# A change to a kernel

A Trainium2 kernel in Tile. Each change is traced through the code before it is run; then its result is given, and at the end why.

## The inputs

From the reference program:

~~~python
D_MODEL = 1024
BATCH = 1
SEQ = 2048
DEPTH = 1
DEC_BATCH = 8
DEC_SEQ = 8
PAST_LEN = 16384
PAGE_SIZE = 128
D_MIX = D_MODEL
D_A = D_MIX // 2
D_B = D_MIX - D_A
A_HEADS = 4
A_HEAD_DIM = D_A // A_HEADS
A_CONV = 4
A_CHUNK = 128
B_CONV = 31
N_MEM = 256
X_HEADS = 4
X_HEAD_DIM = D_MODEL // X_HEADS
D_FF = 2816
F_CONV = 3
EPS = 1e-6
IN_COLS = 2 * D_A + 2 * A_HEADS + 2 * D_B
kernel_name = "hymba_mlstm_conformer_convffn_step"
~~~

The reference program's inputs, by name, type and shape:

~~~text
x_prompt: float32 [1, 2048, 1024]
x_sample: float32 [8, 8, 1024]
mem_prompt: float32 [1, 256, 1024]
state_mlstm_C: float32 [1, 8, 4, 128, 128]
state_mlstm_n: float32 [1, 8, 4, 128]
state_mlstm_m: float32 [1, 8, 4]
state_mlstm_conv: float32 [1, 8, 3, 512]
state_conv: float32 [1, 8, 30, 512]
state_ffn_conv: float32 [1, 8, 2, 2816]
cache_mem_k: float32 [1, 8, 256, 4, 256]
cache_mem_v: float32 [1, 8, 256, 4, 256]
norm_mix: float32 [1, 1024]
w_in: float32 [1, 1024, 2056]
a_conv_w: float32 [1, 4, 512]
a_conv_b: float32 [1, 512]
a_wq: float32 [1, 4, 128, 128]
a_wk: float32 [1, 4, 128, 128]
a_wv: float32 [1, 4, 128, 128]
a_bi: float32 [1, 4]
a_bf: float32 [1, 4]
a_hnorm: float32 [1, 4, 128]
b_conv_w: float32 [1, 31, 512]
b_conv_b: float32 [1, 512]
b_ln_g: float32 [1, 512]
b_ln_b: float32 [1, 512]
w_out: float32 [1, 1024, 1024]
norm_x: float32 [1, 1024]
norm_mem: float32 [1, 1024]
x_wq: float32 [1, 1024, 1024]
x_wk: float32 [1, 1024, 1024]
x_wv: float32 [1, 1024, 1024]
x_wo: float32 [1, 1024, 1024]
norm_ffn: float32 [1, 1024]
f_wup: float32 [1, 1024, 5632]
f_conv_w: float32 [1, 3, 2816]
f_conv_b: float32 [1, 2816]
f_wdown: float32 [1, 2816, 1024]
norm_final: float32 [1024]
~~~

## The kernel

This version passes the check below. Parts that the changes do not touch are left out, as marked.

~~~python
from contextlib import ExitStack
from itertools import cycle
import concourse.bass as bass
import concourse.tile as tile
from concourse import mybir
from concourse.masks import make_identity
from concourse._compat import with_exitstack
F32 = mybir.dt.float32
F32R = mybir.dt.float32r
I32 = mybir.dt.int32
BF16 = mybir.dt.bfloat16
AF = mybir.ActivationFunctionType
# ... lines 13 to 16 left out
P = 128
D = 1024
KT = D // P
L = 2048
NB, NS = 8, 8
# ... lines 22 to 41 left out
FF = 2816
FT = FF // P
# ... lines 44 to 46 left out
NT = L // P
# ... lines 48 to 50 left out
XT_BUFS = 3
T1_ENG = lambda nc: nc.gpsimd
T4_ENG = lambda nc: nc.gpsimd
DOWN_SET = 4
U_BUFS = 10
UP_GROUPS = [4, 2, 4, 4, 4, 4]
C_BLOCKS = [(0, 0), (4, 0), (8, 0), (12, 1)]
BT = 4
HC = BT * P // 2
HS = S // 2
# ... lines 61 to 63 left out
def trunk_kernel(ctx: ExitStack, tc: tile.TileContext, i: dict, o: list):
    nc = tc.nc
    V, A, G, T, SY = nc.vector, nc.scalar, nc.gpsimd, nc.tensor, nc.sync
    (y_prompt, y_sample, C_p, n_p, m_p, mconv_p, conv_p, fconv_p, memk_p, memv_p,
# ... lines 68 to 83 left out
    def stt(out, in0, s, in1, op0, op1):
        V.scalar_tensor_tensor(out=out, in0=in0, scalar=s, in1=in1, op0=op0, op1=op1)
    def tt(out, a, b, op, eng=None):
        (eng or V).tensor_tensor(out=out, in0=a, in1=b, op=op)
# ... lines 88 to 94 left out
    def rsqrt(y, v):
        sh = list(v.shape)
        e = nhalf[:sh[0]]
        for _ in sh[2:]:
# ... lines 99 to 105 left out
    def mm3(out, w, x, first, last):
        mm(out, w[0], x[0], first, False)
        mm(out, w[0], x[1], False, False)
        mm(out, w[1], x[0], False, last)
# ... lines 110 to 119 left out
    rawp = raws.enter_context(tc.tile_pool(name="rawp", bufs=N_RAW))
    ps = ctx.enter_context(tc.tile_pool(name="ps", bufs=1, space=PSUM))
# ... lines 122 to 125 left out
            return ps.tile([P, 512], F32, name="ps" + tag, tag=tag, bufs=PS_BANKS[tag])
# ... lines 127 to 130 left out
    def vec_cols(name, parts):
        tot = sum(r for _, _, r in parts)
        raw = rawp.tile([P, 512], F32, name="raw", tag="raw")
        off = 0
        for key, ap, r in parts:
            SY.dma_start(raw[off:off + r, :P], ap)
            rows[key] = (name, off)
            off += r
        pt = tps()
        transpose(pt[:, :tot], raw[:tot, :P])
# ... lines 141 to 151 left out
    def load_w(pool, src, width=D, bufs=None, gain=None, eng=None, *, raws):
        out = []
        for c in range(0, width, 512):
            rp, nr = raws
            raw = rp.tile([P, 512], F32, name="raw", tag="raw", bufs=nr)
            SY.dma_start(raw, src[:, c:c + 512])
            w = pool.tile([P, 2, 512], F32R, name="wt", tag="wt", bufs=bufs)
            split(w[:, 0], w[:, 1], raw, gain, eng)
            out.append(w)
        return out
    def norm_tiles(xts, junk, eng=None):
        eng = eng or G
        n = len(xts)
        ss = sm.tile([P, 4], F32, name="ss", tag="ss")
        if any(nt < P for _, nt in xts):
            G.memset(ss, 1.0)
        for j, (t, nt) in enumerate(xts):
            act(junk[:nt], t[:nt], AF.Square, accum=ss[:nt, j:j + 1])
        r = sm.tile([P, 4], F32, name="r", tag="r")
        v = sm.tile([P, 4], F32, name="v", tag="v")
        ts(v[:, :n], ss[:, :n], 1.0 / D, ALU.mult, EPS, ALU.add, eng)
        rsqrt(r[:, :n], v[:, :n])
        return r
    def norm_x(xts, junk, eng=None, scale_eng=None):
        r = norm_tiles(xts, junk, eng)
        for j, (t, nt) in enumerate(xts):
# ... lines 178 to 181 left out
    def make_h(xts, gkey, dst, tps, normed=False):
        if not normed:
            norm_x(xts, dst.rearrange("p z k n -> p (z k n)")[:, :D])
        n = sum(nt for _, nt in xts)
        kk = 1 if gkey or n > 256 else 2
        for k in range(0, KT, kk):
# ... lines 188 to 194 left out
            split(dst[:, 0, k:k + kk, :n], dst[:, 1, k:k + kk, :n], pv, col(gkey, k) if gkey else None)
    def load_x(p_src, s_src, ch):
        out = []
        for j in range(2):
            t = xtp.tile([P, D], F32, name="xt", tag="xt")
            SY.dma_start(t, p_src(2 * ch + j))
            out.append((t, P))
        if ch == 0:
            t = rawp.tile([P, D], F32, name="xs", bufs=1)
            SY.dma_start(t[:S], s_src)
            out.append((t, S))
        return out
    def gemm_k(pt, wts, m0, h, n, k):
        w, c = wts[k][m0 // 512], m0 % 512
        mm3(pt[:, :n], (w[:, 0, c:c + P], w[:, 1, c:c + P]), (h[:, 0, k, :n], h[:, 1, k, :n]), k == 0, k == KT - 1)
# ... lines 210 to 212 left out
    def gemm_tm(pt, a, c0, nt, wts, half):
        for k in range(KT):
            mm3(pt[:nt, :], (a[:, 0, k, c0:c0 + nt], a[:, 1, k, c0:c0 + nt]),
                (wts[k][half][:, 0], wts[k][half][:, 1]),
# ... lines 217 to 221 left out
    def split(hi, lo, src, gain=None, eng=None):
        if gain is None:
            A.copy(hi, src)
            tt(lo, src, f(hi), ALU.subtract, eng)
        else:
            act(hi, src, AF.Copy, scale=gain)
            stt(lo, src, gain, f(hi), ALU.mult, ALU.subtract)
    u_d = [[dram(f"u{c}_{b}", [P, CH]) for b in range(NCH)] for c in range(H)]
    us_d = [dram(f"us{c}", [P, NB, HB + NS]) for c in range(H)]
    to_d = [dram(f"to{t}", [P, H, P if t < NT else S]) for t in range(NT + 1)]
    ax_d = [dram(f"ax{c}", [P, H, CH]) for c in range(NCH)]
    cat_d = [dram(f"cat{t}", [P, KT, P if t < NT else S]) for t in range(NT + 1)]
    x1_d = [dram(f"x1_{t}", [P if t < NT else S, D]) for t in range(NT + 1)]
    x2_d = [dram(f"x2_{t}", [P if t < NT else S, D]) for t in range(NT + 1)]
# ... lines 236 to 245 left out
    for j in range(2):
        SY.dma_start(b8[:, j, :4], i["a_bi"][0].partition_broadcast(P))
        SY.dma_start(b8[:, j, 4:], i["a_bf"][0].partition_broadcast(P))
    wg = keep.tile([P, KT, 16], F32R, name="wg")
    gall = keep.tile([P, NT, 8], F32, name="gall")
    gsm = keep.tile([S, 8], F32, name="gsm")
    axs = keep.tile([P, H, NB, 3 + NS], F32, name="axs")
    def first_loads():
        wgr = xtp.tile([P, KT, 8], F32, name="wgr", tag="xt")
        SY.dma_start(wgr, w_in[:, 1024:1032].rearrange("(k p) g -> p k g", p=P))
        for k in range(KT):
            split(wg[:, k, :8], wg[:, k, 8:], wgr[:, k])
        st = xtp.tile([P, D], F32, name="xt", tag="xt")
        SY.dma_start(st[:24, :DA], i["state_mlstm_conv"][0].rearrange("b j c -> (b j) c"))
        pt = tps()
# ... lines 261 to 265 left out
            st = xtp.tile([P, D], F32, name="xt", tag="xt")
# ... lines 267 to 270 left out
            uh = xtp.tile([P, D], F32, name="xt", tag="xt")
# ... lines 272 to 278 left out
    def ogate_part(ch, xts, h, n):
        pts = [mmps() for _ in range(H)]
        if ch == 0:
            for k in range(KT):
                for c in range(H):
                    gemm_k(pts[c], wo_, c * P, h, n, k)
        for c, pt in enumerate(pts):
# ... lines 286 to 289 left out
            ts(tg[:, :n], tg[:, :n], 1.0, ALU.add, hnh[:, c:c + 1], ALU.mult)
            for j, (_, nt) in enumerate(xts):
                SY.dma_start(to_d[2 * ch + j if nt == P else NT][:, c, :], tg[:, j * P:j * P + nt])
# ... lines 293 to 314 left out
    def gates_tm_part(ch, xts, h, n):
        gT = gTs.pop(ch)
        pt = tps()
        for j, (_, nt) in enumerate(xts):
# ... lines 319 to 321 left out
        tt(gv, b8, pv[:, :, :8], ALU.add)
        tt(gv, gv, pv[:, :, 8:], ALU.add)
        if ch == 0:
            tt(gsm, b8[:S, 0], pt[:S, 32:40], ALU.add)
            tt(gsm, gsm, pt[:S, 40:48], ALU.add)
    def glu_part(ch, xts, h, n):
        for c in range(H):
# ... lines 329 to 336 left out
            stt(hu[:, :n], tg[:, :n], 1.0, hu[:, :n], ALU.add, ALU.mult)
# ... lines 338 to 362 left out
    def fold_qk():
        wT = []
        for j in range(2):
# ... lines 366 to 370 left out
            wT.append(t)
        pt = dcps()
        for hh in range(H):
            c = slice(hh * P, hh * P + P)
# ... lines 375 to 380 left out
    def log_gates(pool, g, nt, w):
# ... lines 382 to 384 left out
        stt(ax, x, -1.0, x, ALU.mult, ALU.max)
        act(e, ax, AF.Exp, scale=-1.0)
        ts(d, e, 2.0, ALU.add)
# ... lines 388 to 391 left out
        for c in (15, 13, 11, 9, 7, 5, 3):
            stt(p_, p_, 1.0 / c, s2, ALU.add, ALU.mult)
        stt(p_, p_, 1.0, e, ALU.add, ALU.mult)
        ts(lf, x, 0.0, ALU.min, eng=G)
        stt(lf, p_, -2.0, lf, ALU.mult, ALU.add)
        return lf
    Fs = mc.tile([P, NT, 4], F32, name="Fs")
    av = mc.tile([P, NT, 4], F32, name="av")
    Mx = mc.tile([P, NT, 4], F32, name="Mx")
    ex = mc.tile([P, 3, NT, 4], F32, name="ex")
    m0q = mc.tile([P, NT + 1, 4], F32, name="m0q")
    mlq = mc.tile([P, NT, 4], F32, name="mlq")
# ... lines 404 to 408 left out
    def decays(t0):
        r = slice(t0, t0 + GB)
# ... lines 411 to 430 left out
        for j in range(GB):
            tt(mlq[:, t0 + j], m0q[:, t0 + j], lastv[:, 1, j], ALU.max)
            tt(m0q[:, t0 + j + 1], mlq[:, t0 + j], lastv[:, 0, j], ALU.add, G)
        tt(Mx[:, r], Mx[:, r], m0q[:, r], ALU.max)
        stt(ex[:, 0, r], Mx[:, r], -1.0, Fs[:, r], ALU.mult, ALU.subtract)
# ... lines 436 to 469 left out
    for ch in range(NCH):
# ... lines 471 to 473 left out
        for part in order:
            if part is not None:
                part(*cur)
                if part is gates_tm_part and 2 * ch + 2 in (GB, NT):
                    decays(2 * ch + 2 - GB)
            elif ch + 1 < NCH:
                nxt = input_part(ch + 1)
        if ch == 0:
            fold_qk()
        cur = nxt
    wa1.close()
    def ln_swish(cvo, nt, c0, cat):
        pt = cvlps()
# ... lines 487 to 494 left out
        ts(vv, mv_[:nt, 1:2], EPS, ALU.add, eng=G)
        rsqrt(y, vv)
        stt(nm, mv_[:nt, 0:1], -1.0, y, ALU.mult, ALU.mult)
# ... lines 498 to 507 left out
        stt(yh[:, :, :nt], th[:, :, :nt], 1.0, yh[:, :, :nt], ALU.add, ALU.mult)
        SY.dma_start(cat[:, H:, :], yh[:, :, :nt])
    def conv_taps(ot, src, c, g, view):
# ... lines 511 to 513 left out
        for j in range(1, g):
            for c0 in range(0, n, CH):
# ... lines 516 to 518 left out
                tt(sd, sd, pr, ALU.add, G)
        for j in range(g, CONV_B):
            stt(view(ot), src(j), col("bcw", j * H + c), view(side_ if j == g else ot), ALU.mult, ALU.add)
    def conv_all(load, nt, src, view, outs, g):
        cvo = []
        for c in range(H):
# ... lines 525 to 528 left out
            cvo.append(ot)
        with tc.high_priority():
            for j, cat in enumerate(outs):
# ... lines 532 to 543 left out
    def conv_sample():
        def bt(x):
            return x[:, :NB * (HB + NS)].rearrange("p (b t) -> p b t", b=NB)
        conv_all(lambda ue, c: SY.dma_start(bt(ue), us_d[c]), S, lambda ue, j, c0: bt(ue)[:, :, j:j + NS],
                 lambda x: x.rearrange("p (b t) -> p b t", b=NB), cat_d[NT:], 8)
# ... lines 549 to 554 left out
    xtp = xw = ctx.enter_context(tc.tile_pool(name="xw", bufs=6, side="right", reuse_waits="tile"))
# ... lines 556 to 563 left out
    def head_tail(pool, nd, nt, w, emt, eng=G):
# ... lines 565 to 567 left out
        stt(ab_, dn, -1.0, dn, ALU.mult, ALU.max)
        tt(ab_, ab_, emt, ALU.max)
        V.reciprocal(rd, ab_)
        for j in range(w):
            for hh in range(H):
                junk = pool.tile([P, P], BF16, name="jk", tag="jk", bufs=1)
                act(junk[:nt], nd[:nt, j, hh, :P], AF.Square, accum=ss[:, j, hh:hh + 1])
        tt(v, ss, rd, ALU.mult, eng)
        tt(v, v, rd, ALU.mult, eng)
        ts(v, v, 1.0 / P, ALU.mult, EPS, ALU.add, eng)
# ... lines 578 to 583 left out
        pt = mlps()
# ... lines 585 to 590 left out
    def conv4(acc, ext, view=lambda x: x):
        for c in range(H):
            act(view(acc[:, c]), ext(c, 0), AF.Identity, scale=col("acw", c), bias=col("acb", c))
        for j in range(1, CONV_A):
            for c in range(H):
                ov = view(acc[:, c])
                stt(ov, ext(c, j), col("acw", j * H + c), ov, ALU.mult, ALU.add)
        for c in range(0, H, 2):
# ... lines 599 to 601 left out
            stt(av_, th, 1.0, av_, ALU.add, ALU.mult)
    QKS = (0.5, 0.5 * P ** -0.5)
    def values_of(v, nt, src):
        pt = mlps()
# ... lines 606 to 609 left out
    def decay(dm, k, q, Mb, a, nt, capt, qi=None):
# ... lines 611 to 613 left out
        for hh in range(H):
            stt(dm[:nt, hh, :nt], pm[:nt, hh * nt:(hh + 1) * nt], a[:, hh:hh + 1], capt, ALU.add, ALU.min)
# ... lines 616 to 619 left out
        pt = mlps()
# ... lines 621 to 624 left out
        pt = mlps()
# ... lines 626 to 629 left out
    def recur(nd, qi, v, dm, kw, t):
        for pr in range(2):
            pn = ndps()
            for z in range(2):
                hh, c = 2 * pr + z, slice(z * 129, z * 129 + 129)
# ... lines 635 to 637 left out
            for z in range(2):
                hh, c = 2 * pr + z, slice(z * 129, z * 129 + 129)
                mm(pk[:, c], kw[:, hh], v[:, hh])
                stt(stt_t[:, hh], stt_t[:, hh], ex[:, 2, t, hh:hh + 1], pk[:, c], ALU.mult, ALU.add)
            A.copy(nd[:, 2 * pr:2 * pr + 2], pn[:, :258].rearrange("p (z e) -> p z e", z=2))
    def sample_mlstm():
        def stile(name, w):
            return smp.tile([P, H, w], F32, name=name + "_s", tag=name)
        with tc.tile_pool(name="smp", bufs=1, reuse_waits="tile") as smp:
# ... lines 647 to 662 left out
            mcv = xtp.tile([P, D], F32, name="xt", tag="xt")
# ... lines 664 to 696 left out
            tt(Mm[:, 4:], F2, Mm[:, :4], ALU.add)
# ... lines 698 to 756 left out
            for hh in range(H):
                stt(n1[:, hh * P:(hh + 1) * P], n0[:, hh * P:(hh + 1) * P], cd[:, hh:hh + 1],
                    pnn[:NB, hh * P:(hh + 1) * P], ALU.mult, ALU.add)
# ... lines 760 to 762 left out
            for hh in range(H):
# ... lines 764 to 777 left out
                for z in range(2):
                    pk = mlps()
                    mm(pk, v[:S, hh, :P], kwb[:S, 4 * z:4 * z + 4].rearrange("p b k -> p (b k)"))
                    for b in range(4):
                        bb = 4 * z + b
                        stt(c0t[:, bb], c0t[:, bb], cdB[:, hh, bb:bb + 1], pk[:, b * P:(b + 1) * P], ALU.mult, ALU.add)
# ... lines 784 to 792 left out
            for pr in range(2):
# ... lines 794 to 797 left out
                tt(nd[:S, 0, 2 * pr:2 * pr + 2], nd[:S, 0, 2 * pr:2 * pr + 2],
                   pn[:S, :258].rearrange("p (z e) -> p z e", z=2), ALU.add)
            head_tail(smp, nd, S, 1, exs[:, 1:2], V)
            for _ in range(TAIL_LAG):
                yield
            head_out(nd[:, 0], S, to_d[NT], cat_d[NT], smp)
    def memory_kv():
        with tc.tile_pool(name="kva", bufs=1, side="right", reuse_waits="tile") as kva:
            xts = []
            for j in range(2):
                t = xtp.tile([P, D], F32, name="xt", tag="xt")
                SY.dma_start(t, i["mem_prompt"][0, j * P:(j + 1) * P, :])
                xts.append((t, P))
# ... lines 811 to 813 left out
            for key, out, scr in (("x_wk", memk_p, mk_d), ("x_wv", memv_p, mv_d)):
                for half in range(2):
                    hs = slice(half * 512, half * 512 + 512)
                    pts = [mmps() for _ in range(2)]
                    for k in range(KT):
                        if k % 4 == 0:
                            yield
                        w = load_w(kva, i[key][0][k * P:(k + 1) * P, hs], 512, 3, raws=(kva, 4),
                                   eng=G if k % KV_POOL == KV_POOL - 1 else V)[0]
                        for j in range(2):
                            c = slice(j * P, j * P + P)
                            mm3(pts[j], (hm[:, 0, k, c], hm[:, 1, k, c]), (w[:, 0], w[:, 1]), k == 0, k == KT - 1)
                    for j in range(2):
                        t = kva.tile([P, 512], F32, name="kvo", tag="kvo", bufs=2)
                        A.copy(t, pts[j])
                        SY.dma_start(out[0, 0, j * P:(j + 1) * P].rearrange("m h d -> m (h d)")[:, hs], t)
                        SY.dma_start(scr[j][:, hs], t)
    def transposed(pool, src, ps_):
        mT = pool.tile([P, 2, KT, M], F32R, name="mT")
        for j in range(2):
            t = pool.tile([P, D], F32, name="row", tag="row", bufs=2)
            SY.dma_start(t, src[j])
            for half in range(2):
                pt = ps_()
                for k in range(4):
                    transpose(pt[:, k * P:(k + 1) * P], t[:, half * 512 + k * P:half * 512 + (k + 1) * P])
                ks, js = slice(4 * half, 4 * half + 4), slice(j * P, j * P + P)
                split(mT[:, 0, ks, js], mT[:, 1, ks, js], pt.rearrange("p (k m) -> p k m", k=4))
        return mT
    def fold_keys(pool, dst, mT, ps_):
        def rows_t(r):
            raw = pool.tile([P, D], F32, name="row", tag="row", bufs=2)
            SY.dma_start(raw, i["x_wq"][0][r * P:(r + 1) * P, :])
            wT = pool.tile([P, 2, D], F32R, name="pair", tag="pair", bufs=2)
            for half in range(2):
                pt = ps_()
                hs = slice(half * 512, half * 512 + 512)
                for k in range(4):
                    transpose(pt[:, k * P:(k + 1) * P], raw[:, half * 512 + k * P:half * 512 + (k + 1) * P])
                split(wT[:, 0, hs], wT[:, 1, hs], pt)
            return wT
        out = []
        nxt = rows_t(0)
        for r in range(KT):
            wT, nxt = nxt, rows_t(r + 1) if r + 1 < KT else None
            out.append([])
            for half in range(2):
                pt = ps_()
                for z in range(2):
                    for kt in range(2):
                        k = 4 * half + 2 * z + kt
                        c = slice(k * P, k * P + P)
                        mm3(pt[:, z * M:(z + 1) * M], (wT[:, 0, c], wT[:, 1, c]),
                            (mT[:, 0, k], mT[:, 1, k]), kt == 0, kt == 1)
                w = dst.tile([P, 2, 512], F32R, name="wt", tag="wt")
                split(w[:, 0], w[:, 1], pt, col("g_x", r))
                out[r].append(w)
        return out
    def fold_values(pool, dst, mT, ps_):
        out = [[None] * 2 for _ in range(KT)]
        for hh in range(H):
            for half in range(2):
                hs = slice(half * 512, half * 512 + 512)
                ws = [load_w(pool, i["x_wo"][0][(2 * hh + kt) * P:(2 * hh + kt + 1) * P, hs], 512, 4,
                             raws=(pool, 2))[0] for kt in range(2)]
                for mt in range(2):
                    pt = ps_()
                    for kt in range(2):
                        c = slice(mt * P, mt * P + P)
                        mm3(pt, (mT[:, 0, 2 * hh + kt, c], mT[:, 1, 2 * hh + kt, c]),
                            (ws[kt][:, 0], ws[kt][:, 1]), kt == 0, kt == 1)
                    w = dst.tile([P, 2, 512], F32R, name="wt", tag="wt")
                    split(w[:, 0], w[:, 1], pt)
                    out[2 * hh + mt][half] = w
        return out
    wos = ExitStack()
    def out_pool(name, k0, k1):
        return wos.enter_context(tc.tile_pool(name=name, bufs=2 * (k1 - k0), side="right", reuse_waits="tile"))
# ... lines 892 to 894 left out
    def out_part(t):
        nt = P if t < NT else S
        raw = xw.tile([P, KT, P], F32, name="craw", tag="xt")
        SY.dma_start(raw[:, :, :nt], cat_d[t])
        ct = ctp.tile([P, 2, KT, P], F32R, name="ct", tag="ct")
        split(ct[:, 0, :, :nt], ct[:, 1, :, :nt], raw[:, :, :nt], eng=G if t < OUT_POOL else V)
        xt = xw.tile([P, D], F32, name="xt", tag="xt")
        SY.dma_start(xt[:nt], xp[t * P:(t + 1) * P, :] if t < NT else xs)
        for half in range(2):
            pt = mmps()
            gemm_tm(pt, ct, 0, nt, wout, half)
            hs = slice(half * 512, half * 512 + 512)
            tt(xt[:nt, hs], xt[:nt, hs], pt[:nt], ALU.add)
# ... lines 908 to 933 left out
    def pre_part(ch, j):
        q, k = st_[ch]
        t, c = 2 * ch + j, slice(j * P, j * P + P)
# ... lines 937 to 945 left out
    def recur_part(ch, j):
        if j == 0:
            nds[ch] = m2.tile([P, 2, H, P + 1], F32, name="nd", tag="nd")
        recur(nds[ch][:, j], *pend.pop(2 * ch + j))
# ... lines 950 to 953 left out
    for ch in range(NCH + 2):
# ... lines 955 to 958 left out
        for j in range(2):
# ... lines 960 to 965 left out
            for _ in range(MLSTM_STEPS):
                next(side, None)
            for _ in range(FOLD_STEPS):
                next(fold, None)
            if ch == NCH + 1 and j == 0:
                for _ in side:
# ... lines 972 to 974 left out
            if ch == NCH + 1 and j == 1:
                out_part(NT)
        if ch == FOLD_AT:
            for _ in fold:
# ... lines 979 to 983 left out
    for _ in side:
        pass
    pt = mlps()
# ... lines 987 to 991 left out
    pt = mlps()
# ... lines 993 to 996 left out
    pt = mlps()
    transpose(pt[:4, :P], n4)
    n4r = xtp.tile([P, D], F32, name="xt", tag="xt")
    V.tensor_copy(n4r[:4, :P], pt[:4, :P])
    SY.dma_start(n_p[0, 0], n4r[:4, :P])
    SY.dma_start(m_p[0], m0q[0:1, NT])
    pt = mlps()
    for c in range(H):
        transpose(pt[:3, c * P:(c + 1) * P], axe[NCH - 1][:, c, CH:CH + 3])
    mcv = xtp.tile([P, D], F32, name="xt", tag="xt")
# ... lines 1007 to 1015 left out
    def rows_in(t):
        nt = P if t < NT else S
        xt = xtp.tile([P, D], F32, name="xt", tag="xt")
        SY.dma_start(xt[:nt], x1_d[t])
        h = hp.tile([P, 2, KT, P], F32R, name="h", tag="h")
        r = norm_tiles([(xt, nt)], h.rearrange("p z k n -> p (z k n)")[:, :D])
        for k in range(0, KT, 4):
# ... lines 1023 to 1025 left out
            split(h[:, 0, k:k + 4, :nt], h[:, 1, k:k + 4, :nt],
# ... lines 1027 to 1030 left out
    def softmax(pt, p, nt, scale, nscale, w=2):
# ... lines 1032 to 1042 left out
    def scores(t, half):
        _, h, r = ins_[t]
        pt = scps()
        gemm_tm(pt, h, 0, P, wf, half)
        p = prp.tile([P, 2, M], F32, name="p", tag="p")
        softmax(pt, p, P, r[:, 1:2], r[:, 2:3])
        probs[t, half] = p
    pTs = {}
    def probs_t(t):
        pTs[t] = pT = op.tile([P, 2, KT, P], F32R, name="pT", tag="pT")
        for half in range(2):
            p = probs.pop((t, half))
# ... lines 1055 to 1057 left out
            ks = slice(4 * half, 4 * half + 4)
            split(pT[:, 0, ks], pT[:, 1, ks], pt.rearrange("p (k t) -> p k t", k=4))
    def out_rows(t):
        xt = ins_.pop(t)[0]
        pT = pTs.pop(t)
        for half in range(2):
            pt = mmps()
            gemm_tm(pt, pT, 0, P, mo, half)
            hs = slice(half * 512, half * 512 + 512)
            tt(xt[:, hs], xt[:, hs], pt, ALU.add)
        SY.dma_start(x2_d[t], xt)
    def sample_attention():
        def row_tile(ap, pool=None):
            if pool is None:
                t = xtp.tile([P, D], F32, name="xt", tag="xt")
            else:
                t = pool.tile([P, D], F32, name="wt", tag="wt", bufs=4)
            SY.dma_start(t, ap)
            return t
        def token_gemm(lhs, src):
            def weights(k0):
                return [row_tile(src[k * P:(k + 1) * P, :], pp) for k in range(k0, k0 + 2)]
            ws = weights(0)
            pt = smps()
            for k0 in range(0, KT, 2):
                yield
                now, ws = ws, weights(k0 + 2) if k0 + 2 < KT else None
# ... lines 1085 to 1088 left out
        xt = xtp.tile([P, D], F32, name="xt", tag="xt")
        for z in range(2):
            SY.dma_start(xt[z * S:(z + 1) * S], x1_d[NT])
        r = norm_tiles([(xt, P)], hp.tile([P, 2, KT, P], F32R, name="h", tag="h").rearrange("p z k n -> p (z k n)")[:, :D])
        h = pp.tile([P, KT, S], F32, name="hs", tag="hs")
        pt = tps()
# ... lines 1095 to 1101 left out
        def only(b, src):
            c = slice(b % 4 * NS, (b % 4 + 1) * NS)
# ... lines 1104 to 1110 left out
        pt = yield from token_gemm(h, i["x_wq"][0])
        qt = pp.tile([P, 512], F32, name="qt", tag="rows", bufs=2)
        act(qt, pt, AF.Copy, scale=r[:, 0:1])
        pt = tps()
# ... lines 1115 to 1118 left out
        def keys(b):
            kts = [row_tile(i["cache_mem_k"][0, b, j * P:(j + 1) * P].rearrange("m h d -> m (h d)")) for j in range(2)]
            kT = [pp.tile([P, 4, M], F32, name="kT", tag="wt", bufs=4) for _ in range(2)]
# ... lines 1122 to 1131 left out
        for b in range(NB):
            yield
            nxt = keys(b + 1) if b + 1 < NB else None
# ... lines 1135 to 1139 left out
            kT = nxt
            if b % 4 == 3:
# ... lines 1142 to 1148 left out
                prs.append(pr)
        ox = pp.tile([P, KT, S], F32, name="ox", tag="hs")
# ... lines 1151 to 1165 left out
        xt = pp.tile([P, 512], F32, name="xts", tag="rows", bufs=2)
        for z in range(2):
            SY.dma_start(xt[z * S:(z + 1) * S], x1_d[NT][:, z * 512:(z + 1) * 512])
        pt = yield from token_gemm(ox, i["x_wo"][0])
        tt(xt, xt, pt, ALU.add)
        for z in range(2):
            SY.dma_start(x2_d[NT][:, z * 512:(z + 1) * 512], xt[z * S:(z + 1) * S])
    with tc.tile_pool(name="fk", bufs=1, reuse_waits="tile") as fk:
        mT = transposed(fk, mk_d, scps)
        wf = fold_keys(fk, wfp, mT, scps)
    for t in range(2 * NCH - 2, NT):
        out_part(t)
    wos.close()
    hp = at1.enter_context(tc.tile_pool(name="hp", bufs=2, reuse_waits="tile"))
    prp = at1.enter_context(tc.tile_pool(name="prp", bufs=4, reuse_waits="tile"))
    at2 = ExitStack()
    mop = at2.enter_context(tc.tile_pool(name="mop", bufs=16, side="right", reuse_waits="tile"))
    ins_[0] = rows_in(0)
    for half in range(2):
        scores(0, half)
    with tc.tile_pool(name="fv", bufs=1, side="right", reuse_waits="tile") as fv:
        mT = transposed(fv, mv_d, mmps)
        mo = fold_values(fv, mop, mT, mmps)
    op = at2.enter_context(tc.tile_pool(name="op", bufs=1, side="right", reuse_waits="tile"))
    pp = at2.enter_context(tc.tile_pool(name="pp", bufs=1, side="right", reuse_waits="tile"))
    side = sample_attention()
    B11, B21, B22, T3, T1, T2, T4 = range(7)
    def utile(n):
        return fe_.tile([P, HC + HS], F32, name="u", tag="u", bufs=U_BUFS)[:, :n]
    def block_input(blk):
        t0, smp = blk
        n = HC + (HS if smp else 0)
        R = [fe_.tile([P, 2, KT // 2, HC + HS], F32R, name=f"R{q}", tag=f"R{q}") for q in range(7)]
        def half(z):
            xts = []
            for tid, r0, nt in [(t0 + 2 * z, 0, P), (t0 + 2 * z + 1, 0, P)] + ([(NT, z * HS, HS)] if smp else []):
                if z == 0 and nt == P:
                    t = xw.tile([P, D], F32, name="xt", tag="xt")
                else:
                    t = fe_.tile([P, D], F32, name="xt", tag="xt", bufs=XT_BUFS)
                SY.dma_start(t[:nt], x2_d[tid][r0:r0 + nt])
                norm_x([(t, nt)], fe_.tile([P, D], BF16, name="junk", tag="junk"), V)
                xts.append((t, nt))
            return xts
        def feature(xts, k):
            pt = tps()
            c = 0
            for t, nt in xts:
                transpose(pt[:, c:c + nt], t[:nt, k * P:(k + 1) * P])
                c += nt
            return pt[:, :n]
        xts, xts1 = half(0), half(1)
        for k in range(KT):
            q, kk = (B11, B21)[k // 4], k % 4
            split(R[q][:, 0, kk, :n], R[q][:, 1, kk, :n], feature(xts, k), col("g_ffn", k))
        xts = xts1
        for k in range(KT // 2):
            def hi(q):
                return R[q][:, 0, k, :n]
            def lo(q):
                return R[q][:, 1, k, :n]
            b12, t1, t2, t3, t4 = [utile(n) for _ in range(5)]
            act(b12, feature(xts, k), AF.Copy, scale=col("g_ffn", k))
            tt(t1, b12, f(hi(B11)), ALU.subtract, T1_ENG(nc))
            tt(t1, t1, f(lo(B11)), ALU.subtract, T1_ENG(nc))
            pt, g = feature(xts, k + 4), col("g_ffn", k + 4)
            split(hi(B22), lo(B22), pt, g)
            stt(t2, pt, g, t1, ALU.mult, ALU.subtract)
            stt(t3, pt, g, b12, ALU.mult, ALU.subtract)
            tt(t4, f(hi(B21)), t2, ALU.subtract, T4_ENG(nc))
            tt(t4, t4, f(lo(B21)), ALU.add, T4_ENG(nc))
            for q, x in ((T3, t3), (T1, t1), (T2, t2), (T4, t4)):
                split(hi(q), lo(q), x)
        return R, n
    for t in range(NT):
        if t + 1 < NT:
            ins_[t + 1] = rows_in(t + 1)
            scores(t + 1, 0)
        probs_t(t)
        if t + 1 < NT:
            scores(t + 1, 1)
        else:
            for _ in side:
# ... lines 1249 to 1255 stand in the diff
    at2.close()
    wtps = [ctx.enter_context(tc.tile_pool(name=f"wtf{z}", bufs=n, side="right", reuse_waits="tile"))
            for z, n in enumerate(WT_BUFS)]
    f2 = ctx.enter_context(tc.tile_pool(name="f2", bufs=2, side="right", reuse_waits="tile"))
    fps = banks("A", "A", "A", "D", "F", "E")
    carry = fe_.tile([P, FT, 2], F32, name="carry")
    G.memset(carry, 0.0)
    fst = fe_.tile([P, FT, 2 * NB], F32, name="fst")
    cy_s = fe_.tile([P, FT, 2 * NB], F32, name="cy_s")
    def sample_state():
        fsr = i["state_ffn_conv"][0].rearrange("b j c -> (b j) c")
        for q0 in range(0, FT, 8):
            nq = min(8, FT - q0)
            t = fe_.tile([P, D], F32, name="xt", tag="xt", bufs=XT_BUFS)
            SY.dma_start(t[:16, :nq * P], fsr[:, q0 * P:(q0 + nq) * P])
            pt = tps()
            for q_ in range(nq):
                transpose(pt[:, q_ * 16:(q_ + 1) * 16], t[:16, q_ * P:(q_ + 1) * P])
            V.tensor_copy(fst[:, q0:q0 + nq], pt[:, :nq * 16].rearrange("p (q j) -> p q j", q=nq))
    wt_turn = cycle([z for z, n in enumerate(WT_BUFS) for _ in range(n)])
    def wtile(shape):
        return wtps[next(wt_turn)].tile(shape, F32R, name="wt", tag="wt")
    def load_pair(src):
        raw = f2.tile([P, KT, 2 * P], F32, name="raw", tag="raw")
        SY.dma_start(raw, src.rearrange("(k p) m -> p k m", p=P))
        a11, a12, a21, a22 = [raw[:, k:k + 4, c:c + P] for c in (0, P) for k in (0, 4)]
        s1, s2, s3, s4 = [f2.tile([P, KT // 2, P], F32, name="s", tag="s", bufs=4) for _ in range(4)]
        tt(s1, a21, a22, ALU.add, G)
        tt(s2, s1, a11, ALU.subtract, G)
        tt(s3, a11, a21, ALU.subtract, G)
        tt(s4, a12, s2, ALU.subtract, G)
        out = []
        for j, x in enumerate((a11, a12, s4, s3, s1, s2, a22)):
            w = wtile([P, 2, KT // 2, P])
            split(w[:, 0], w[:, 1], x, eng=G if j in LO_POOL else V)
            out.append(w)
        return out
    def conv_states(q0, nq):
        for src, dst, nr in ((carry, fconv_p[0, 0], 2), (cy_s, fconv_s[0].rearrange("b j c -> (b j) c"), 2 * NB)):
            pt = tps()
            for q_ in range(nq):
                transpose(pt[:nr, q_ * P:(q_ + 1) * P], src[:, q0 + q_])
            t = f2.tile([P, BT * P + S], F32, name="fo", tag="y")
            V.tensor_copy(t[:nr, :nq * P], pt[:nr, :nq * P])
            SY.dma_start(dst[:, q0 * P:(q0 + nq) * P], t[:nr, :nq * P])
    wup = i["f_wup"][0]
    wdn = i["f_wdown"][0]
    def block_products(ws, R, n):
        def prod(q):
            pt = fps()
            for k in range(KT // 2):
                mm3(pt[:, :n], (ws[q][:, 0, k], ws[q][:, 1, k]), (R[q][:, 0, k, :n], R[q][:, 1, k, :n]),
                    k == 0, k == KT // 2 - 1)
            return pt[:, :n]
        c1, u2, u3 = [utile(n) for _ in range(3)]
        A.copy(c1, prod(B11))
        yield 0, 0, c1, prod(B21), None
        p3, p7, p5 = prod(B22), prod(T3), prod(T1)
        tt(u2, c1, prod(T2), ALU.add)
        tt(u3, u2, p7, ALU.add)
        tt(u2, u2, p5, ALU.add)
        yield 1, 1, u3, p5, c1
        yield 0, 1, u2, p3, u2
        yield 1, 0, u3, prod(T4), u3
# ... lines 1320 to 1326 stand in the diff
        ys = []
        for tid, nt in tiles:
            yt = xw.tile([P, D], F32, name="yt", tag="xt")
            SY.dma_start(yt[:nt], x2_d[tid])
# ... lines 1331 to 1339 stand in the diff
                fes, fss = [], []
                for fi in (f0, f0 + 1):
                    fe = f2.tile([P, 2 + BT * P], F32, name="fe", tag="fe")
                    G.tensor_copy(fe[:, :2], carry[:, fi])
                    fes.append(fe)
                    if smp:
                        fs = f2.tile([P, NB, 2 + NS], F32, name="fs", tag="fs")
                        G.tensor_copy(fs[:, :, :2], fst[:, fi].rearrange("p (b j) -> p b j", b=NB))
                        fss.append(fs)
                for m, z, u, pt, _ in block_products(wa_, R, n):
                    for c, s_ in parts(smp):
                        if s_:
                            def v4(x):
                                return x[:, c].rearrange("p (b t) -> p b t", t=NS)
                            out = fss[m][:, NB // 2 * z:NB // 2 * (z + 1), 2:]
                        else:
                            def v4(x):
# ... lines 1357 to 1362 stand in the diff
                    G.tensor_copy(carry[:, fi], fe[:, npr:npr + 2])
                    y = f2.tile([P, BT * P + S], F32, name="y", tag="y")
                    act(y[:, :npr], fe[:, :npr], AF.Identity, scale=col("fcw", fi), bias=col("fcb", fi))
                    for j in (1, 2):
                        stt(y[:, :npr], fe[:, j:j + npr], col("fcw", j * FT + fi), y[:, :npr], ALU.mult, ALU.add)
                    if smp:
                        fs = fss[m]
                        G.tensor_copy(cy_s[:, fi].rearrange("p (b j) -> p b j", b=NB), fs[:, :, NS:])
                        yv = y[:, npr:ntok].rearrange("p (b t) -> p b t", b=NB)
                        act(yv, fs[:, :, :NS], AF.Identity, scale=col("fcw", fi), bias=col("fcb", fi))
                        for j in (1, 2):
                            stt(yv, fs[:, :, j:j + NS], col("fcw", j * FT + fi), yv, ALU.mult, ALU.add)
                    act(y[:, :ntok], y[:, :ntok], AF.Gelu_apprx_tanh)
                    yts.append(y)
                for j, (m, z, u, pt, tmp) in enumerate(block_products(wg_, R, n)):
                    if tmp is None:
                        tmp = utile(n)
                    tt(tmp, u, pt, ALU.add)
                    for c, s_ in parts(smp):
                        yv = yts[m][:, npr + z * HS:npr + (z + 1) * HS] if s_ else yts[m][:, z * HC:(z + 1) * HC]
                        tt(yv, yv, tmp[:, c], ALU.mult, G if j in MUL_POOL else V)
                for y in yts:
                    ht = f2.tile([P, 2, BT * P + S], F32R, name="ht", tag="ht", bufs=4)
                    split(ht[:, 0, :ntok], ht[:, 1, :ntok], y[:, :ntok])
# ... lines 1387 to 1427 stand in the diff
        'a_conv_w', 'a_conv_b', 'a_wq', 'a_wk', 'a_wv', 'a_bi', 'a_bf', 'a_hnorm', 'b_conv_w', 'b_conv_b',
        'b_ln_g', 'b_ln_b', 'w_out', 'norm_x', 'norm_mem', 'x_wq', 'x_wk', 'x_wv', 'x_wo', 'norm_ffn', 'f_wup',
        'f_conv_w', 'f_conv_b', 'f_wdown', 'norm_final']
_OUTS = [(1, L, D), (NB, NS, D),
         (1, 1, H, P, P), (1, 1, H, P), (1, 1, H), (1, 1, CONV_A - 1, DA), (1, 1, HB, DA), (1, 1, 2, FF),
         (1, 1, M, 4, 256), (1, 1, M, 4, 256),
         (1, NB, H, P, P), (1, NB, H, P), (1, NB, H), (1, NB, CONV_A - 1, DA), (1, NB, HB, DA), (1, NB, 2, FF)]
def kernel(**inputs):
    import numpy as _np
    import concourse.bacc as _bacc
    import concourse.tile as _tile
    from concourse.bass_utils import run_bass_kernel_spmd as _run
    nc = _bacc.Bacc("TRN2", target_bir_lowering=False, num_devices=1, dynamic_dma_scratch_size=1024)
    arrays, ins = {}, {}
    for name in _INS:
        a = _np.ascontiguousarray(inputs[name])
        arrays[f"in_{name}"] = a
        ins[name] = nc.dram_tensor(f"in_{name}", a.shape, mybir.dt.from_np(a.dtype), kind="ExternalInput").ap()
    outs = [nc.dram_tensor(f"out_{j}", s, F32, kind="ExternalOutput").ap() for j, s in enumerate(_OUTS)]
    with _tile.TileContext(nc, schedule_with_timeline_sim=True) as tc:
        trunk_kernel(tc, ins, outs)
    r = _run(nc, [arrays], core_ids=[0])
    return tuple(r.results[0][f"out_{j}"] for j in range(len(_OUTS)))
~~~

## The check

Each version is built for the chip and then run in the instruction-level simulator with its race detector on. The run must end, and the outputs must be finite and agree with the reference within bounds. A version can fail by a data race, a semaphore race, a deadlock, NaN or inf, wrong values, a read of memory that it has not written, or a refusal by the build. The simulator fills memory that was never written with NaN and refuses most reads of bytes that still belong to an earlier tile. Tile gives a tile its slot at its first write; tiles of one tag take their slots in the order in which the code first writes them, while other ready work may be reordered; a deadlock over slots is found when the kernel is built.

## Change 1, to the kernel above

~~~diff
--- before.py
+++ after.py
@@ -1249,7 +1249,7 @@
                 pass
             at1.close()
             fe_ = ctx.enter_context(tc.tile_pool(name="fe", bufs=1, reuse_waits="tile"))
-            nxt = block_input(C_BLOCKS[0])
+            nxt_ = [block_input(C_BLOCKS[0])]
         for _ in range(SIDE_STEPS):
             next(side, None)
         out_rows(t)
@@ -1320,7 +1320,7 @@
     def parts(smp):
         return ((slice(0, HC), 0), (slice(HC, HC + HS), 1)) if smp else ((slice(0, HC), 0),)
     for bi, (t0, smp) in enumerate(C_BLOCKS):
-        R, n = nxt
+        R, n = nxt_.pop()
         npr = BT * P
         ntok = npr + (S if smp else 0)
         tiles = [(t0 + j, P) for j in range(BT)] + ([(NT, S)] if smp else [])
@@ -1331,9 +1331,47 @@
             ys.append(yt)
         if smp:
             sample_state()
+        pend_down = []
+        def load_down(fbase, gsz, hts, last_):
+            wds = []
+            for f0 in range(fbase, fbase + gsz, 2):
+                raw = f2.tile([P, 2, D], F32, name="raw", tag="raw")
+                SY.dma_start(raw, wdn[f0 * P:(f0 + 2) * P, :].rearrange("(z p) d -> p z d", p=P))
+                ws = []
+                for z in range(2):
+                    for c in range(0, D, 512):
+                        w = wtile([P, 2, 512])
+                        split(w[:, 0], w[:, 1], raw[:, z, c:c + 512])
+                        ws.append(w)
+                wds += [ws[:2], ws[2:]]
+            if last_ and bi + 1 < len(C_BLOCKS):
+                nxt_.append(block_input(C_BLOCKS[bi + 1]))
+            if last_:
+                nf = fe_.tile([P, D], F32, name="nf", tag="xt", bufs=XT_BUFS)
+                SY.dma_start(nf, i["norm_final"].partition_broadcast(P))
+            outs = [(j, half) for j in range(len(tiles)) for half in range(2)]
+            sets = [outs[:DOWN_SET]] + [[x] for x in outs[DOWN_SET:]]
+            for set_ in sets:
+                pts = [fps() for _ in set_]
+                for z0 in range(0, gsz, 2):
+                    for (j, half), pt in zip(set_, pts):
+                        nt = tiles[j][1]
+                        cs = slice(j * P, j * P + nt)
+                        for z in range(z0, z0 + 2):
+                            mm3(pt[:nt], (hts[z][:, 0, cs], hts[z][:, 1, cs]),
+                                (wds[z][half][:, 0], wds[z][half][:, 1]), z == 0, z == gsz - 1)
+                for (j, half), pt in zip(set_, pts):
+                    (tid, nt), yt = tiles[j], ys[j]
+                    hs = slice(half * 512, half * 512 + 512)
+                    tt(yt[:nt, hs], yt[:nt, hs], pt[:nt], ALU.add)
+                    if half and last_:
+                        r = norm_tiles([(yt, nt)], fe_.tile([P, D], BF16, name="junk", tag="junk"), V)
+                        stt(yt[:nt], yt[:nt], r[:nt, 0:1], nf[:nt], ALU.mult, ALU.mult)
+                        SY.dma_start(y_prompt[0, tid * P:(tid + 1) * P, :] if tid < NT
+                                     else y_sample.rearrange("b t d -> (b t) d"), yt[:nt])
         fbase = 0
         for gsz in UP_GROUPS:
-            hts, wds = [], []
+            hts = []
             for f0 in range(fbase, fbase + gsz, 2):
                 wa_ = load_pair(wup[:, f0 * P:(f0 + 2) * P])
                 wg_ = load_pair(wup[:, FF + f0 * P:FF + (f0 + 2) * P])
@@ -1357,6 +1395,8 @@
                                 return x[:, c]
                             out = fes[m][:, 2 + z * HC:2 + (z + 1) * HC]
                         tt(out, v4(u), v4(pt), ALU.add)
+                if pend_down:
+                    pend_down.pop()()
                 yts = []
                 for m, fi in enumerate((f0, f0 + 1)):
                     fe = fes[m]
@@ -1387,41 +1427,13 @@
                     hts.append(ht)
             if bi + 1 == len(C_BLOCKS):
                 conv_states(fbase, gsz)
-            for f0 in range(fbase, fbase + gsz, 2):
-                raw = f2.tile([P, 2, D], F32, name="raw", tag="raw")
-                SY.dma_start(raw, wdn[f0 * P:(f0 + 2) * P, :].rearrange("(z p) d -> p z d", p=P))
-                ws = []
-                for z in range(2):
-                    for c in range(0, D, 512):
-                        w = wtile([P, 2, 512])
-                        split(w[:, 0], w[:, 1], raw[:, z, c:c + 512])
-                        ws.append(w)
-                wds += [ws[:2], ws[2:]]
-            if fbase + gsz == FT and bi + 1 < len(C_BLOCKS):
-                nxt = block_input(C_BLOCKS[bi + 1])
-            if fbase + gsz == FT:
-                nf = fe_.tile([P, D], F32, name="nf", tag="xt", bufs=XT_BUFS)
-                SY.dma_start(nf, i["norm_final"].partition_broadcast(P))
-            outs = [(j, half) for j in range(len(tiles)) for half in range(2)]
-            sets = [outs[:DOWN_SET]] + [[x] for x in outs[DOWN_SET:]]
-            for set_ in sets:
-                pts = [fps() for _ in set_]
-                for z0 in range(0, gsz, 2):
-                    for (j, half), pt in zip(set_, pts):
-                        nt = tiles[j][1]
-                        cs = slice(j * P, j * P + nt)
-                        for z in range(z0, z0 + 2):
-                            mm3(pt[:nt], (hts[z][:, 0, cs], hts[z][:, 1, cs]),
-                                (wds[z][half][:, 0], wds[z][half][:, 1]), z == 0, z == gsz - 1)
-                for (j, half), pt in zip(set_, pts):
-                    (tid, nt), yt = tiles[j], ys[j]
-                    hs = slice(half * 512, half * 512 + 512)
-                    tt(yt[:nt, hs], yt[:nt, hs], pt[:nt], ALU.add)
-                    if half and fbase + gsz == FT:
-                        r = norm_tiles([(yt, nt)], fe_.tile([P, D], BF16, name="junk", tag="junk"), V)
-                        stt(yt[:nt], yt[:nt], r[:nt, 0:1], nf[:nt], ALU.mult, ALU.mult)
-                        SY.dma_start(y_prompt[0, tid * P:(tid + 1) * P, :] if tid < NT
-                                     else y_sample.rearrange("b t d -> (b t) d"), yt[:nt])
+            last_ = fbase + gsz == FT
+            def down(hts=hts, gsz=gsz, f_=fbase, last_=last_):
+                load_down(f_, gsz, hts, last_)
+            if last_:
+                down()
+            else:
+                pend_down.append(down)
             fbase += gsz
 _INS = ['x_prompt', 'x_sample', 'mem_prompt', 'state_mlstm_C', 'state_mlstm_n', 'state_mlstm_m',
         'state_mlstm_conv', 'state_conv', 'state_ffn_conv', 'cache_mem_k', 'cache_mem_v', 'norm_mix', 'w_in',
~~~

### Trace

1. Hunks in order.
 - Hunk 1: `nxt = block_input(...)` becomes the one-element list `nxt_`.
 - Hunk 2: `R, n = nxt_.pop()`.
 - Hunk 3: adds `pend_down` and `load_down`, which uses tag `raw` (f2), the `wt` tiles of `wtps`, `fps` banks, `ht` reads, and on the last group `block_input`, `nf` and the norm. `wds` leaves the group loop.
 - Hunk 4: `if pend_down: pend_down.pop()()` between the products of `wa_` and the conv.
 - Hunk 5: the inline down block is removed. A closure runs at once if `last_`, otherwise it is queued.

2. Do names and bindings hold? `down(hts=hts, gsz=gsz, f_=fbase, last_=last_)` binds at definition, before `fbase += gsz` and before `hts = []` makes a new list. `bi`, `tiles` and `ys` are read through closures within the same `bi`. UP_GROUPS sums to 22 = FT. Group 5 has `last_` true (18+4) and runs at once. Group 4's closure is popped in group 5's first pair, so no closure is lost. `nxt_` gets one append per block for bi 0 to 2 and one pop per block. These are correct.

3. Does a deferred `ht` get overwritten? `bufs=4`. Group 0 writes four. Group 1's first `ht` is written after `pend_down.pop()()`, which emits every read of the four. Group 1 has two, group 2 pops before its own first. Closed by the position of the pop ahead of `yts = []`.

4. Other f2 tags. `raw` has 2 slots: both `load_pair` raws have all their readers emitted before the down raws. `fe` has 2 slots, both held across the down, but `load_down` allocates no `fe`. `y` is allocated after the pop. `u` is allocated by the down only through `block_input` on `last_`, at its old position. The accumulation into `yt` runs in group order 0, 1, ..., 5, with the norm on 5. No fault here.

5. PSUM: `fps = banks("A","A","A","D","F","E")`, six banks in turn. The `wa_` generator is drained before the pop, so none of its banks is live. The down set takes 4 consecutive banks and the singles follow. The `wg_` products hold at most five. The phase of the rotation does not matter for capacity. Each accumulation chain has its own bank, so no second `first` clears bits of an open chain, the hazard that the Trainium skill's PSUM page gives.

6. The `wt` tiles. `wtile` hands out slots of `wtps` with `wt_turn`, a cycle of period N = sum(WT_BUFS). Each tile is 2·512·4 = 4096 bytes in both shapes. First-write order in group 1's first pair is now:
 - `wa_`: 7 tiles, all read by the drained products.
 - `wg_`: 7 tiles, read only by `block_products(wg_, R, n)`, which stands after the pop.
 - down of group 0: gsz = 4, so 2 raws × 2 z × 2 halves = 8 tiles.
 
 Before the change both sevens had all their readers emitted ahead of the eight. Now 7 + 8 = 15 are live together. Is N at least 15? WT_BUFS is left out, so space must bound it.

7. Bytes per partition alive beside `wtf*` (HC = 256, HS = 32 with S = NB·NS = 64, so 288 columns):
 - fe_: R 7 × 2·4·288·4 = 64512; `u` 10 × 1152 = 11520; `xt` 3 × 4096 = 12288; `junk` 2048; `carry` 176, `fst` 1408, `cy_s` 1408. Sum 93360.
 - xw: 6 × 4096 = 24576.
 - f2: `raw` 2 × 8192 = 16384; `s` 4 × 2048 = 8192; `fe` 2 × 2056 = 4112; `fs` 2 × 320 = 640; `y` 2 × 2304 = 4608; `ht` 4 × 4608 = 18432. Sum 52368.
 - Total 170304.
 
 The Trainium skill's SBUF page gives 224 KiB = 229376 bytes active per partition. The rest is 59072, which is 14.4 tiles. So N ≤ 14 even with nothing else allocated. N = 14 takes 57344 and leaves 1728 for the DMA scratch (`dynamic_dma_scratch_size=1024`), the identity for transposes (512 bytes in fp32) and the column tables. `fcw` and `fcb` alone are 88 columns = 352 bytes, and 1024 + 512 + 352 = 1888 > 1728. If the scratch is taken at that size, N ≤ 13.

8. Can a slot come free anyway? Take N = 13. `wg_` holds 7 and the down tiles z0h0, z0h1, z1h0, z1h1, z2h0, z2h1 take 6. The seventh, z3h0, goes to the pool that held the tile 13 places earlier, and by the cycle's period all n slots of that pool are held by live tiles. Does a down tile release early? `outs` runs over 4 tiles × 2 halves and every set reads all z of its half, down to `z == gsz - 1`. Every down output needs z3, so none finishes; the last two, (3,0) and (3,1), also wait for a bank that an unfinished sum holds, so their reads of the down tiles stay outstanding and no wd is released.

9. Can the `wg_` products run first, since ready work may be reordered? They write `fps` tiles that come after the down's 8 in code (4 + 4 singles for C_BLOCKS[0], smp = 0). Eight consecutive calls cover all six entries of the cycle. Under first-write order per tag, the first `wg_` product waits for down tiles of its tag to be written. The later down tiles reuse banks of the first set, which are freed only when `tt(yt..., pt...)` has read finished sums. Those sums need z3. The product `prod(B11)` is ninth, on the cycle entry of the down's third tile (1,0), also unfinished. The number of slots behind each tag is left out, but PSUM has 8 banks and `tps` needs at least one, so at most one spare bank could exist beyond the six. The cycle below takes it that no such spare exists.

10. The cycle then reads: z3h0's split waits for a `wg_` slot; the `wg_` reader waits for a PSUM slot; that slot waits for a down sum; that sum waits for z3h0. If N were 14 only z3h1 would be missing, the half-0 sums could finish, and an escape by reordering would be conceivable. Step 7 leaves no room for that N. Smaller N only tightens it.

11. The first occurrence is block 0, group 1, first pair. Groups 3, 4 and 5 pop a gsz = 4 down as well; group 2's pop needs only 4 + 7 = 11. The last group runs its down directly, as before.

12. Weighing: bindings, `ht`, `raw`, accumulation order and bank capacity hold. The `wt` demand of 15 live tiles against at most 14, in all likelihood 13 or fewer, is a circular wait over slots that the build would find. Nothing else found competes with it. The forecast is a deadlock while the kernel is built.

Verdict before the run: it deadlocks (chance of passing: 6 in 100).

### Result

The version deadlocked.

~~~text
DeadlockException: Deadlock detected!
Tile yt_19143 (needed by I-19144, InstDMACopy from kernel.py::1330) is waiting for a slot of tag 'xt' of pool 'xw' (bufs=6); all of that tag's slots are held by xt_18801, xt_18811, yt_14897, yt_14899, yt_14901, yt_14903.
Tile xt_23067 (needed by I-23068, InstDMACopy from kernel.py::1206) is waiting for a slot of tag 'xt' (without tag= or offset=, a tile's tag is its name) of pool 'fe' (bufs=3); all of that tag's slots are held by nf_18993, xt_18821, xt_18831.
Tile psE_15771 (needed by I-15772, InstMatmult from kernel.py::105) is waiting for a slot of tag 'E' of pool 'ps' (bufs=1); all of that tag's slots are held by psE_15687.
Tile raw_15955 (needed by I-15956, InstDMACopy from kernel.py::1280) is waiting for a slot of tag 'raw' (without tag= or offset=, a tile's tag is its name) of pool 'f2' (bufs=2); all of that tag's slots are held by raw_15673, raw_15924.
Tile fe_16357 (needed by I-16358, InstTensorCopy from kernel.py::1381) is waiting for a slot of tag 'fe' (without tag= or offset=, a tile's tag is its name) of pool 'f2' (bufs=2); all of that tag's slots are held by fe_15986, fe_15988.
Tile wt_15681 (needed by I-15682, InstTensorCopy from kernel.py::224) is waiting for a slot of tag 'wt' (without tag= or offset=, a tile's tag is its name) of pool 'wtf1' (bufs=6); all of that tag's slots are held by wt_15532, wt_15535, wt_15538, wt_15541, wt_15675, wt_15678.
Tile psA_15785 (needed by I-15786, InstMatmult from kernel.py::105) is waiting for a slot of tag 'A' of pool 'ps' (bufs=3); all of that tag's slots are held by psA_15688, psA_15689, psA_15690.
Tile psD_15844 (needed by I-15845, InstMatmult from kernel.py::105) is waiting for a slot of tag 'D' of pool 'ps' (bufs=1); all of that tag's slots are held by psD_15743.
Tile psF_15857 (needed by I-15858, InstMatmult from kernel.py::105) is waiting for a slot of tag 'F' of pool 'ps' (bufs=1); all of that tag's slots are held by psF_15757.
[cut]
~~~

## Trying a fix

Steps 6 to 10 found it: `wt_15681` is z3h0, the seventh down tile. Pool `wtf1` (6 slots) is full with four `wg_` tiles, `wt_15532` to `wt_15541`, plus z2h0 and z2h1, `wt_15675` and `wt_15678`. The message is cut. Loading `wg_` after the pop removes the overlap.

~~~diff
--- before.py
+++ after.py
@@ -1375,5 +1375,4 @@
             for f0 in range(fbase, fbase + gsz, 2):
                 wa_ = load_pair(wup[:, f0 * P:(f0 + 2) * P])
-                wg_ = load_pair(wup[:, FF + f0 * P:FF + (f0 + 2) * P])
                 fes, fss = [], []
                 for fi in (f0, f0 + 1):
@@ -1398,4 +1397,5 @@
                 if pend_down:
                     pend_down.pop()()
+                wg_ = load_pair(wup[:, FF + f0 * P:FF + (f0 + 2) * P])
                 yts = []
                 for m, fi in enumerate((f0, f0 + 1)):
~~~

Each batch of `wt` tiles, seven, up to eight, then seven, now has all its readers in code before the next batch is written, so no batch waits on a later one. The `raw` and `s` tiles keep the same order of use, and no space is added. The down still runs deferred. The remaining risk is a fault hidden behind the deadlock; the `ht`, `fe` and PSUM counts show none. Chance of passing: 90 in 100.

The patched version passed the check.

The run confirms the move for the check; the patched version was not run on a chip. It cures the fault. It gives up the `wg_` load's place ahead of the `wa_` products, also in pairs with no pending down. "The `raw` and `s` tiles keep the same order of use" is false of `raw`: where a down is popped, its raws now come before `wg_`'s. No other place needs mending.

## Why change 1 failed

Within a tag, slots are granted in first-write order, and a slot comes free only after its tile's readers. The first half is stated under "The check"; the deadlock message fits the second, since the `wg_` tiles that it names as holders still had readers to come. Before the change, the products of `wa_` and `wg_` had drained both sets ahead of the down's first `wt` tile. The patch restores that for the deferred down: only a drained `wa_` precedes it.

On a chip. The build stops while the instructions are being ordered, so no program exists and nothing reaches a chip.

The trace in hindsight. Steps 6 to 10 decided it and hold. The recounted sums agree: 93360 + 24576 + 52368 = 170304, leaving 59072, or 14.4 tiles.

`WT_BUFS` and the PSUM bank counts were left out. Step 7 bounded the first by space, and its exclusion of 14 rested on the scratch and tables. The message settles `wtf1` at 6, and the spacing of its tiles points to 13 in total. It also shows `A` with 3 slots and `D`, `E`, `F` with 1 each, so step 9's possible spare bank did not exist behind those tags.

To carry over. When deferred work is called between loading a weight set and using it, add that set's tiles to the tiles of the same rotating tag that the deferred work holds at once. If the total exceeds the slots, check whether the set's later readers also wait for anything behind the deferred work, such as the PSUM slots here.
